# Pre-norm sum of squares on the tensor engine: from one fp32 matmul to a high/low pair of float32r matmuls, with new operand buffers and their set-up

A Trainium2 kernel in raw Bass, reviewed for correctness before it was run.

## The reference

~~~python
import jax, jax.numpy as jnp
from jax import lax
import numpy as np
D_MODEL = 1024
BATCH = 1
SEQ = 512
DEPTH = 2
N_MIXERS = 2
N_MLA_LAYERS = (DEPTH + 1) // 2
N_HGRN_LAYERS = DEPTH // 2
N_NORMS_PER_LAYER = 6
D_FF = 2816
MLA_HEADS = 8
QK_NOPE_DIM = 128
QK_ROPE_DIM = 64
V_HEAD_DIM = 128
Q_LORA_RANK = 256
KV_LORA_RANK = 128
ROPE_THETA = 10000.0
Q_BLOCK = 128
HGRN_HEADS = 8
HGRN_F_DIM = D_MODEL // HGRN_HEADS
HGRN_I_DIM = D_MODEL // HGRN_HEADS
CHUNK = 64
EPS = 1e-6
MAX_POS_OFFSET = 4096
kernel_name = "hybrid_mla_hgrn2_macaron_encoder"
def rmsnorm(x, gain):
    xf = x.astype(jnp.float32)
    y = xf * lax.rsqrt(jnp.mean(xf * xf, axis=-1, keepdims=True) + EPS)
    return (y * gain.astype(jnp.float32)).astype(x.dtype)
def swiglu(h, w_in, w_out):
    gate, up = jnp.split(h @ w_in, 2, axis=-1)
    return (jax.nn.silu(gate) * up) @ w_out
def rope_tables(positions, dtype):
    inv_freq = ROPE_THETA ** (-jnp.arange(0, QK_ROPE_DIM, 2, dtype=jnp.float32) / QK_ROPE_DIM)
    ang = positions.astype(jnp.float32)[..., None] * inv_freq
    return jnp.cos(ang).astype(dtype), jnp.sin(ang).astype(dtype)
def rope(t, cos, sin):
    t1, t2 = jnp.split(t, 2, axis=-1)
    return jnp.concatenate([t1 * cos - t2 * sin, t1 * sin + t2 * cos], axis=-1)
def mla(h, positions, w_in, q_norm, kv_norm, w_uq, w_ukv, w_o):
    B, S, _ = h.shape
    c_q, c_kv, k_r = jnp.split(h @ w_in, [Q_LORA_RANK, Q_LORA_RANK + KV_LORA_RANK], axis=-1)
    c_q = rmsnorm(c_q, q_norm)
    c_kv = rmsnorm(c_kv, kv_norm)
    q = (c_q @ w_uq).reshape(B, S, MLA_HEADS, QK_NOPE_DIM + QK_ROPE_DIM)
    q_nope, q_rope = jnp.split(q, [QK_NOPE_DIM], axis=-1)
    kv = (c_kv @ w_ukv).reshape(B, S, MLA_HEADS, QK_NOPE_DIM + V_HEAD_DIM)
    k_nope, v = jnp.split(kv, [QK_NOPE_DIM], axis=-1)
    cos, sin = rope_tables(positions, h.dtype)
    q_rope = rope(q_rope, cos[:, :, None], sin[:, :, None])
    k_rope = rope(k_r, cos, sin)
    scale = (QK_NOPE_DIM + QK_ROPE_DIM) ** -0.5
    nb = S // Q_BLOCK
    def to_blocks(t):
        return t.reshape(B, nb, Q_BLOCK, *t.shape[2:]).swapaxes(0, 1)
    def attend(blk):
        qn, qr = blk
        s = (jnp.einsum('bqhd,bkhd->bhqk', qn, k_nope)
             + jnp.einsum('bqhr,bkr->bhqk', qr, k_rope))
        p = jax.nn.softmax(s.astype(jnp.float32) * scale, axis=-1)
        return jnp.einsum('bhqk,bkhd->bqhd', p.astype(v.dtype), v)
    o = lax.map(attend, (to_blocks(q_nope), to_blocks(q_rope)))
    o = o.swapaxes(0, 1).reshape(B, S, MLA_HEADS * V_HEAD_DIM)
    return o @ w_o
def gated_chunk_scan(q, k, v, log_f):
    BB, S, H, DK = q.shape
    DV = v.shape[-1]
    n = S // CHUNK
    def to_chunks(t):
        return t.reshape(BB, n, CHUNK, H, t.shape[-1]).transpose(1, 0, 3, 2, 4)
    qc, kc, vc = to_chunks(q), to_chunks(k), to_chunks(v)
    bc = jnp.cumsum(to_chunks(log_f), axis=-2)
    lower = jnp.tril(jnp.ones((CHUNK, CHUNK), dtype=bool))[:, :, None]
    def step(state, inp):
        qt, kt, vt, bt = inp
        diff = jnp.where(lower, bt[:, :, :, None, :] - bt[:, :, None, :, :], -jnp.inf)
        scores = jnp.einsum('bhtd,bhsd,bhtsd->bhts', qt, kt, jnp.exp(diff))
        o = scores @ vt + jnp.einsum('bhtd,bhdv->bhtv', qt * jnp.exp(bt), state)
        b_last = bt[:, :, -1:, :]
        state = (jnp.exp(b_last[:, :, 0, :, None]) * state
                 + jnp.einsum('bhsd,bhsv->bhdv', kt * jnp.exp(b_last - bt), vt))
        return state, o
    state0 = jnp.zeros((BB, H, DK, DV), jnp.float32)
    _, o = lax.scan(step, state0, (qc, kc, vc, bc))
    return o.transpose(1, 0, 3, 2, 4).reshape(BB, S, H, DV)
def hgrn2(h, layer_idx, w_in, lower_bound, out_norm, w_o):
    B, S, _ = h.shape
    q, z_fw, z_bw, i, g = jnp.split(h @ w_in, 5, axis=-1)
    sm = jax.nn.softmax(lower_bound.astype(jnp.float32), axis=1)
    lb = (jnp.cumsum(sm, axis=1) - sm[:, :1])[:, layer_idx]
    lbb = lb[:, None, None, :]
    z = jnp.stack([z_fw, z_bw]).astype(jnp.float32)
    log_f = jnp.logaddexp(jnp.log(lbb), jnp.log1p(-lbb) + jax.nn.log_sigmoid(z))
    k = -jnp.expm1(log_f)
    q = jax.nn.silu(q).astype(jnp.float32)
    i = i.astype(jnp.float32)
    def heads(t):
        return t.reshape(*t.shape[:-1], HGRN_HEADS, t.shape[-1] // HGRN_HEADS)
    def flip(t):
        return t[:, ::-1]
    qq = jnp.concatenate([q, flip(q)], axis=0)
    ii = jnp.concatenate([i, flip(i)], axis=0)
    ff = jnp.concatenate([log_f[0], flip(log_f[1])], axis=0)
    kk = jnp.concatenate([k[0], flip(k[1])], axis=0)
    o = gated_chunk_scan(heads(qq), heads(kk), heads(ii), heads(ff))
    o = o[:B] + flip(o[B:])
    o = rmsnorm(o, out_norm.reshape(HGRN_HEADS, HGRN_I_DIM)) * heads(jax.nn.silu(g.astype(jnp.float32)))
    return o.reshape(B, S, D_MODEL).astype(h.dtype) @ w_o
def setup_inputs(seed: int = 0) -> dict:
    key = jax.random.key(seed)
    ks = jax.random.split(key, 15)
    def w(k, shape, fan_in):
        return jax.random.normal(k, shape, jnp.float32) * fan_in ** -0.5
    def gain(k, shape):
        return 1.0 + 0.05 * jax.random.normal(k, shape, jnp.float32)
    x = jax.random.normal(ks[0], (BATCH, SEQ, D_MODEL), jnp.float32)
    positions = (jnp.arange(SEQ, dtype=jnp.int32)[None, :]
                 + jax.random.randint(ks[1], (BATCH, 1), 0, MAX_POS_OFFSET, dtype=jnp.int32))
    norm_gains = gain(ks[2], (DEPTH, N_NORMS_PER_LAYER, D_MODEL))
    ffn_w_in = w(ks[3], (DEPTH, 2, D_MODEL, 2 * D_FF), D_MODEL)
    ffn_w_out = w(ks[4], (DEPTH, 2, D_FF, D_MODEL), D_FF)
    mla_w_in = w(ks[5], (N_MLA_LAYERS, D_MODEL, Q_LORA_RANK + KV_LORA_RANK + QK_ROPE_DIM), D_MODEL)
    mla_q_norm = gain(ks[6], (N_MLA_LAYERS, Q_LORA_RANK))
    mla_kv_norm = gain(ks[7], (N_MLA_LAYERS, KV_LORA_RANK))
    mla_w_uq = w(ks[8], (N_MLA_LAYERS, Q_LORA_RANK, MLA_HEADS * (QK_NOPE_DIM + QK_ROPE_DIM)), Q_LORA_RANK)
    mla_w_ukv = w(ks[9], (N_MLA_LAYERS, KV_LORA_RANK, MLA_HEADS * (QK_NOPE_DIM + V_HEAD_DIM)), KV_LORA_RANK)
    mla_w_o = w(ks[10], (N_MLA_LAYERS, MLA_HEADS * V_HEAD_DIM, D_MODEL), MLA_HEADS * V_HEAD_DIM)
    hgrn_w_in = w(ks[11], (N_HGRN_LAYERS, D_MODEL, 5 * D_MODEL), D_MODEL)
    hgrn_lower_bound = 0.1 * jax.random.normal(ks[12], (2, DEPTH, HGRN_HEADS * HGRN_F_DIM), jnp.float32)
    hgrn_out_norm = gain(ks[13], (N_HGRN_LAYERS, D_MODEL))
    hgrn_w_o = w(ks[14], (N_HGRN_LAYERS, D_MODEL, D_MODEL), D_MODEL)
    return {"x": x, "positions": positions, "norm_gains": norm_gains,
            "ffn_w_in": ffn_w_in, "ffn_w_out": ffn_w_out,
            "mla_w_in": mla_w_in, "mla_q_norm": mla_q_norm, "mla_kv_norm": mla_kv_norm,
            "mla_w_uq": mla_w_uq, "mla_w_ukv": mla_w_ukv, "mla_w_o": mla_w_o,
            "hgrn_w_in": hgrn_w_in, "hgrn_lower_bound": hgrn_lower_bound,
            "hgrn_out_norm": hgrn_out_norm, "hgrn_w_o": hgrn_w_o}
def reference(x, positions, norm_gains, ffn_w_in, ffn_w_out, mla_w_in, mla_q_norm, mla_kv_norm,
              mla_w_uq, mla_w_ukv, mla_w_o, hgrn_w_in, hgrn_lower_bound, hgrn_out_norm, hgrn_w_o):
    for l in range(DEPTH):
        g = norm_gains[l]
        x = x + 0.5 * rmsnorm(swiglu(rmsnorm(x, g[0]), ffn_w_in[l, 0], ffn_w_out[l, 0]), g[1])
        h = rmsnorm(x, g[2])
        j = l // N_MIXERS
        if l % N_MIXERS == 0:
            m = mla(h, positions, mla_w_in[j], mla_q_norm[j], mla_kv_norm[j],
                    mla_w_uq[j], mla_w_ukv[j], mla_w_o[j])
        else:
            m = hgrn2(h, l, hgrn_w_in[j], hgrn_lower_bound, hgrn_out_norm[j], hgrn_w_o[j])
        x = x + rmsnorm(m, g[3])
        x = x + 0.5 * rmsnorm(swiglu(rmsnorm(x, g[4]), ffn_w_in[l, 1], ffn_w_out[l, 1]), g[5])
    return x
_drawn_inputs = setup_inputs
def setup_inputs(seed=0):
    import zlib
    import numpy as np
    out = dict(_drawn_inputs(seed))
    spreads = {}
    factors = {'hgrn_lower_bound': 8.0}
    for name, (base, spread) in spreads.items():
        noise = np.random.default_rng([zlib.crc32(name.encode()), seed]).standard_normal(out[name].shape)
        drawn = base * np.exp(spread * noise) if base else spread * noise
        out[name] = __import__('jax').numpy.asarray(drawn.astype(out[name].dtype))
    for name, factor in factors.items():
        out[name] = (out[name] * factor).astype(out[name].dtype)
    return out
~~~

## The kernel before

This version passed the check below.

Parts that the change does not touch are left out, as marked.

~~~python
from contextlib import ExitStack, contextmanager
import numpy as np
import concourse.bass as bass
from concourse import mybir
F32 = mybir.dt.float32
F32R = mybir.dt.float32r
I32 = mybir.dt.int32
U32 = mybir.dt.uint32
ACT = mybir.ActivationFunctionType
ALU = mybir.AluOpType
AX = mybir.AxisListType.X
P = 128
D_MODEL, SEQ, DEPTH, D_FF = 1024, 512, 2, 2816
HEADS = 8
HALF = HEADS // 2
KB = D_MODEL // P
FB = D_FF // P
TB = SEQ // P
Q_RANK, KV_RANK, ROPE = 256, 128, 64
THETA = 10000.0
EPS = 1e-6
SCALE = float(P + ROPE) ** -0.5
N_NORMS = 6
TILE = 8 * P
DOWN_PARTS = (8, 8, 6)
SUB = 32
MASKED = (1, 2, 4, 8, 16)
N_MASKS = len(MASKED)
GAIN_COL = 0
QN_COL = DEPTH * N_NORMS * KB
KVN_COL = QN_COL + Q_RANK // P
ON_COL = KVN_COL + KV_RANK // P
LB_COL = ON_COL + HEADS
N_COLS = LB_COL + 2 * DEPTH * HEADS
C_IDENT, C_ONES = 0, P
C_FREQ = 2 * P
C_SIGN = C_FREQ + 1
C_MASK = C_SIGN + 1
N_CONST = C_MASK + N_MASKS * SUB
MLA_TILES = 5 + 2 + 1 + KB
MADE_TILES = 2
MADE_BLOCKS = 2 * HEADS
WHILE_ROOT_OF_MLA, WHILE_CHUNK_OF_MLA = 3, 10
TWO_PI = 2 * np.pi
PI_A = 6.28125
PI_B = float(np.float32(np.round((TWO_PI - PI_A) * 2**22) / 2**22))
PI_C = float(np.float32(TWO_PI - PI_A - PI_B))
PI_MAX = float(np.nextafter(np.float32(np.pi), np.float32(0)))
ROUND = 1.5 * 2**23
QUARTERS = 4
PAIR = HEADS // QUARTERS
N = PAIR * SEQ
CELLS = PAIR * TB
QUARTER_TILES = 5 * PAIR
Z_TILES = 2 * PAIR
SCORES = 1 + len(MASKED)
LEVELS_UP = 1 + 8
# ... lines 58 to 68 left out
UNIT_COUNT = unit_order()
UNITS = len(UNIT_COUNT)
N_CHUNK_SIGNALS = 5 * KB + 3 + KB
WHILE_LOADING, WHILE_ROOT, WHILE_CHUNK = 11, 1, 5
SUMMED_BY_PE = (0, 1, 2, 3)
RING = 4
ENTRY = 4
EXTRA = 2
UP_TILES, DOWN_TILES = 2 * FB, KB * len(DOWN_PARTS)
FFN_TILES = UP_TILES + DOWN_TILES
HGRN_TILES = QUARTERS * QUARTER_TILES + KB
HGRN_OUT = QUARTERS * QUARTER_TILES
LATE = (HGRN_OUT + RING, HGRN_OUT + RING + 1, HGRN_OUT + RING + 2)
TILES_OF = {"ffn": FFN_TILES, "mla": MLA_TILES, "hgrn": HGRN_TILES}
SUBLAYERS = [("ffn", 0, 0, 1), ("mla", 0, 2, 3), ("ffn", 1, 4, 5),
             ("ffn", 2, 6, 7), ("hgrn", 0, 8, 9), ("ffn", 3, 10, 11)]
PAIRS_FIRST = (ENTRY + EXTRA) // 2
UP_LOOPS = (UP_TILES - ENTRY - EXTRA) // RING
# ... lines 87 to 98 left out
TILE_SLOT = tile_slots()
def tiles_freed_for(n):
    earlier = [m for m in range(n) if TILE_SLOT[m] == TILE_SLOT[n]]
    return earlier[-1] + 1 if earlier else None
MLA_LORA = 3
MLA_UNITS = HEADS // 2 * TB
MLA_BANKS = ([0, 1, 4, 5, 6] + [(4, 5, 0, 1)[i % 4] for i in range(HEADS + HEADS)]
             + [i % 4 for i in range(HEADS)] + [4, 5, 6, 7, 0, 1, 4, 5])
MLA_Q, MLA_ROPE, MLA_V, MLA_OUT = (5 + i * HEADS for i in range(4))
GROUPS_BEFORE_MLA = UP_TILES + KB
LORA_STATISTICS = 3
GROUPS_OF = {"ffn": UP_TILES + KB, "mla": len(MLA_BANKS), "hgrn": HGRN_TILES}
# ... lines 111 to 129 left out
@contextmanager
def loop(engine, times, *rates, stream=None):
    before = [(count.base, count.more) for count, _ in rates]
    first = stream.tile if stream else 0
# ... lines 134 to 143 left out
        stream.tile = first + times * (stream.tile - first)
def build(nc, x, w_up, w_down, w_mla, w_turned, w_hgrn, columns, consts, positions, out):
    ctx = ExitStack()
    with ctx:
        def sb(name, shape, dt=F32):
            return ctx.enter_context(nc.sbuf_tensor(name, shape, dt))
        def sem(name):
            return ctx.enter_context(nc.semaphore(name))
        const = sb("const", [P, N_CONST])
        ident = const[:, C_IDENT:C_IDENT + P]
        ones = const[:, C_ONES:C_ONES + P]
        cols = sb("cols", [P, N_COLS])
        half_cols = sb("half_cols", [P, QN_COL])
        xt = sb("xt", [P, KB, SEQ])
        xg_hi = sb("xg_hi", [P, KB, SEQ], F32R)
        xg_lo = sb("xg_lo", [P, KB, SEQ], F32R)
        turned_raw = nc.alloc_sbuf_tensor_at("turned_raw", [P, 3, TILE], F32, offset=nc.sbuf_base - 3 * TILE * 4)
        y = sb("y", [P, KB, SEQ])
        sq = sb("sq", [P, 2, SEQ])
        sq_at = nc.sbuf_base - 2 * SEQ * 4
        keys_sum = nc.alloc_sbuf_tensor_at("keys_sum", [P, N], F32, offset=sq_at)
        o_first = nc.alloc_sbuf_tensor_at("o_first", [P, 2, SEQ], F32R, offset=sq_at)
        pos = sq[:, 0, :].bitcast(I32)
        sqsum = sb("sqsum", [P, SEQ])
        r_pre = sb("r_pre", [P, SEQ])
        root = sb("root", [P, 4 * TB])
        recip = sb("recip", [P, 4 * TB])
        rr_pre = sb("rr_pre", [P, TB])
        t_a = sb("t_a", [P, SEQ])
        t_b = sb("t_b", [P, SEQ])
        t_c = sb("t_c", [P, SEQ])
        t_d = sb("t_d", [P, SEQ])
        cos = sb("cos", [P, SEQ])
        sin = sb("sin", [P, SEQ])
        k_crossed = nc.alloc_sbuf_tensor_at("k_crossed", [P, N], F32, offset=nc.sbuf_base - 2 * SEQ * 4)
        eps = sb("eps", [P, 1])
        lb = sb("lb", [P, 2, HEADS])
        one_lb = sb("one_lb", [P, 2, HEADS])
        bound = r_pre[:, 0:6 * HEADS].rearrange("p (n d h) -> p n d h", n=3, d=2)
        att = sb("att", [P, 2, 4, 2])
        variance = sb("variance", [P, 3 * TB])
        def slab(name, size):
            sb(name, [P, size // 4])
            return nc.sbuf_base - size
        arena_bytes = 2 * FB * SEQ * 4
        arena_at = slab("arena", arena_bytes)
        ring_at = slab("ring", RING * 2 * TILE * 4)
        used = [0]
        def within(name, shape, dt=F32):
            size = int(np.prod(shape[1:])) * 4
            at, used[0] = used[0], used[0] + size
            assert used[0] <= arena_bytes, name
            return nc.alloc_sbuf_tensor_at(name, shape, dt, offset=arena_at + at)
        hid_hi = within("hid_hi", [P, FB, SEQ], F32R)
        hid_lo = within("hid_lo", [P, FB, SEQ], F32R)
# ... lines 199 to 226 left out
        def tile_slot(n, at):
            return (nc.alloc_sbuf_tensor_at(f"raw{n}", [P, TILE], F32, offset=at),
                    nc.alloc_sbuf_tensor_at(f"w_lo{n}", [P, TILE], F32R, offset=at),
                    nc.alloc_sbuf_tensor_at(f"w_hi{n}", [P, TILE], F32R, offset=at + 4 * TILE))
        slots = [tile_slot(n, ring_at + n * 8 * TILE) for n in range(RING)]
        slots += [tile_slot(RING + n, arena_at + arena_bytes - (EXTRA - n) * 8 * TILE) for n in range(EXTRA)]
        slots += [tile_slot(RING + EXTRA + n, arena_at + n * 8 * TILE) for n in range(len(LATE))]
        MADE = len(slots)
        slots += [tile_slot(MADE + n, made_at + n * 8 * TILE) for n in range(MADE_TILES)]
        raw, w_lo, w_hi = zip(*slots)
        psum = ctx.enter_context(nc.psum_tensor("psum", [P, 8, SEQ], F32))
        STAT, WIDE = 2, 3
        LORA_STAT, LORA_WIDE = 7, (0, 1)
        SCORE, TURN, PV = 4, 0, 2
        ENTRY_BANKS = (0, 1, 4, 5, 6, 7)
        IDLE_BANK = 7
        FINAL_BANKS = (0, 4, 5, 6, 7)
        LONG_RING = (0, 1, 4, 5)
        MASKED_BANK, FIFTH_BANK, UNIT_BANKS = 6, 6, (7, 2)
        TAIL_BANKS = 3, UNIT_BANKS[UNITS % 2]
        cols_in = sem("cols_in")
        const_in = sem("const_in")
        turned_in = sem("turned_in")
        block_made = sem("block_made")
# ... lines 251 to 265 left out
        pre_sq = sem("pre_sq")
        pre_summed = sem("pre_summed")
        lora_sq = sem("lora_sq")
        stat_done = sem("stat_done")
        root_done = sem("root_done")
        recip_made = sem("recip_made")
# ... lines 272 to 350 left out
        def _(sp):
            stream = Stream()
            tile = Count()
            def load(src, blocks=8, after=None):
                if after is not None:
                    sp.wait_ge(w_free, after)
# ... lines 357 to 371 left out
            for j in range(0, KB, 2):
                load(w_up[0, j // 2])
                for k in (j, j + 1):
                    sp.dma_start(xt[:, k, :], x[k]).then_inc(x_in[k], 16)
            sp.dma_start(const[:, :], consts).then_inc(const_in, 16)
            for n in range(EXTRA):
                load(w_up[0, ENTRY + n])
# ... lines 379 to 417 left out
        def _(pool):
            stream = Stream()
            hi = Count()
            def split(blocks=8):
# ... lines 422 to 424 left out
                pool.tensor_tensor(w_lo[slot][:, 0:n], raw[slot][:, 0:n],
                                   w_hi[slot][:, 0:n].bitcast(F32), ALU.subtract).then_inc(w_ready, 1)
            def skip(n):
                hi.more += n
                stream.tile += n
            for s, (kind, _, _, _) in enumerate(SUBLAYERS):
# ... lines 431 to 442 left out
                elif kind == "mla":
                    for n in range(MADE_TILES):
                        pool.wait_ge(made_hi, n + 1)
                        pool.tensor_tensor(w_lo[MADE + n][:, :], raw[MADE + n][:, :], w_hi[MADE + n][:, :].bitcast(F32),
                                           ALU.subtract).then_inc(made_ready, 1)
                    for _ in range(ENTRY + EXTRA, MLA_TILES):
                        split()
# ... lines 450 to 455 left out
        def _(pe):
# ... lines 457 to 468 left out
            closed = [True]
            bank_of_last = [None]
            def mm3(ps, w, hi, lo, start, stop):
                slot, at, n = w
# ... lines 473 to 486 left out
            def tile_before_is_free(instruction):
                if not closed[0]:
                    instruction.then_inc(w_free, 1)
                closed[0] = False
# ... lines 491 to 499 left out
            def next_bank(ring):
# ... lines 501 to 503 left out
                return psum[:, bank_of_last[0], :]
            def group_into(ps, slot, hi, lo, middle=None, later=None):
                for k in range(KB):
                    first, last = mm3(ps, (slot, k * P, P), hi[:, k, :], lo[:, k, :], k == 0, k == KB - 1)
# ... lines 508 to 522 left out
                with loop(pe, n // len(ring), (ready, len(ring)), (bank_free, len(ring)), stream=stream):
                    for _ in ring:
                        group(xg_hi, xg_lo, ring)
            def post_statistics():
                pe.wait_ge(sq_added, added.next(KB - 1))
                for b in range(TB):
                    first = pe.matmul(psum[:, STAT, b:b + 1], sqsum[:, b * P:(b + 1) * P], ones[:, 0:1],
                                      start=b == 0, stop=False, skip_group_check=True)
                    if b == 0:
                        close(first)
                pe.wait_ge(sq_ready, squared.next(KB))
                for b in range(TB):
                    last = pe.matmul(psum[:, STAT, b:b + 1], sq[:, (KB - 1) % 2, b * P:(b + 1) * P], ones[:, 0:1],
                                     start=False, stop=b == TB - 1, skip_group_check=True)
                last.then_inc(stat_done, 1)
                last_bank.append(bank_of_last[0])
            def pre_statistics():
                pe.wait_ge(const_in, 16)
                pe.wait_ge(pre_summed, summed.next())
                for b in range(TB):
                    last = pe.matmul(psum[:, STAT, b:b + 1], sqsum[:, b * P:(b + 1) * P], ones[:, 0:1],
                                     start=True, stop=True)
                last.then_inc(stat_done, 1)
            def pre_sums():
                pe.wait_ge(const_in, 16)
                pe.wait_ge(pre_summed, summed.next())
                pe.matmul(psum[:, WIDE, :], ones, sqsum[:, :], start=True, stop=True).then_inc(stat_done, 1)
            def keep_clock(times, src=const):
                for _ in range(times):
                    pe.matmul(psum[:, IDLE_BANK, 0:2 * P], src[:, 0:P], src[:, 0:2 * P], start=True, stop=True)
            def widen(at=0, bank=WIDE):
                for b in range(TB):
                    column = recip[:, at + b:at + b + 1].to_broadcast([P, P])
                    last = pe.transpose(psum[:, bank, b * P:(b + 1) * P], column, ident)
                last.then_inc(wide_done, 1)
            def last_chunk_of_three(tiles, banks):
                k = KB - 1
                at = slice(k * P, k * P + P)
                def high(g):
                    return pe.matmul(banks[g], w_hi[tiles[g]][:, at], xg_hi[:, k, :], start=False, stop=False)
                def low_weights(g):
                    return pe.matmul(banks[g], w_lo[tiles[g]][:, at], xg_hi[:, k, :], start=False, stop=False)
                def low_chunk(g):
                    return pe.matmul(banks[g], w_hi[tiles[g]][:, at], xg_lo[:, k, :], start=False, stop=True)
                high(0)
                low_weights(0)
                high(1)
                low_weights(1)
                pe.wait_ge(chunk_ready, chunk.next())
                low_chunk(0).then_inc(group_done, 1)
                high(2).then_inc(w_free, 1)
# ... lines 574 to 614 left out
            def first_entry():
# ... lines 616 to 624 left out
                def low_chunks(c, begin=0, end=ENTRY):
                    if not begin:
                        pe.wait_ge(chunk_ready, chunk.next())
                    for g in range(begin, end):
# ... lines 629 to 677 left out
            def ffn(s):
                entry((0, 0, 0, 2) if s else None)
                for g in range(ENTRY + 1, ENTRY + EXTRA):
                    group_into(open_entry_group(g), open_tile(by_dve=True), xg_hi, xg_lo)
# ... lines 682 to 713 left out
            def mla():
# ... lines 715 to 719 left out
                def lora_statistics():
                    pe.wait_ge(lora_sq, MLA_LORA)
                    for n, src in enumerate((sq[:, 0, :], sq[:, 1, :], t_c[:, :])):
                        for b in range(TB):
                            col = b if n < 2 else TB + b
                            last = pe.matmul(psum[:, LORA_STAT, col:col + 1], src[:, b * P:(b + 1) * P], ones[:, 0:1],
                                             start=n == 0 and b == 0, stop=n == 2 and b == TB - 1, skip_group_check=True)
                    last.then_inc(stat_done, 1)
                def widen_lora():
                    pe.wait_ge(recip_made, recips.next(2))
# ... lines 730 to 850 left out
            def hgrn():
# ... lines 852 to 967 left out
                def o_statistics(n, heads, bank):
# ... lines 969 to 971 left out
                    for h in heads:
                        for b in range(TB):
                            last = pe.matmul(psum[:, bank, h * TB + b:h * TB + b + 1], o_sq[:, h, b * P:(b + 1) * P],
                                             ones[:, 0:1], start=True, stop=True)
                    last.then_inc(stat_done, 1)
                def widen_o(n, h, bank):
                    if h and bank == TAIL_BANKS[0]:
# ... lines 979 to 1124 left out
            def carry(n, j):
                pe.matmul(psum[:, FINAL_BANKS[n], :], ident, xt[:, j, :], start=True, stop=False)
            def add(n, j):
                pe.wait_ge(y_scaled, n + 1)
                pe.matmul(psum[:, FINAL_BANKS[n], :], ident, y[:, j, :], start=False, stop=True).then_inc(x_summed, 1)
# ... lines 1130 to 1139 left out
        def _(act):
# ... lines 1141 to 1164 left out
            def take_root(parts, bank=STAT):
                act.wait_ge(stat_done, stat.next())
                for at, n, width in parts:
                    last = act.activation(root[:, at:at + n], psum[:, bank, at:at + n], ACT.Sqrt,
# ... lines 1169 to 1208 left out
            def enter_end():
                act.wait_ge(stat_done, stat.next())
                act.activation(sqsum[:, :], psum[:, WIDE, :], ACT.Sqrt, bias=eps[:, :],
                               scale=1.0 / D_MODEL).then_inc(root_done, 1)
                hi_part()
            def silu_gate():
                act.wait_ge(drained, out_of_psum.next())
                act.activation(t_c[:, :], t_a[:, :], ACT.Silu).then_inc(silu_done, 1)
                out_of_psum.more += 1
            def angles():
# ... lines 1219 to 1262 left out
            def mla():
# ... lines 1264 to 1290 left out
                act.wait_ge(wide_done, wide.next(3))
                act.activation(r_pre[:, :], psum[:, WIDE, :], ACT.Copy).then_inc(r_ready, 1)
                hi_part()
                hi_part()
# ... lines 1295 to 1531 left out
        def _(dve):
# ... lines 1533 to 1545 left out
            step = Count()
            group_n, entry_n, fifth, listed = [0], [0], [None], [False]
            def bank():
                n = group_n[0]
# ... lines 1550 to 1560 left out
                dve.reciprocal(recip[:, at:at + n], root[:, at:at + n]).then_inc(recip_made, 1)
            def post_norm():
                reciprocals(TB)
                dve.wait_ge(wide_done, wide.next())
            def gains_of(s, j):
                post = SUBLAYERS[s][3]
                return (half_gain if SUBLAYERS[s][0] == "ffn" else gain)(post, j)
            def normed(j):
                dve.tensor_tensor(t_a[:, :], y[:, j, :], psum[:, WIDE, :], ALU.mult).then_inc(dve_step, 1)
                dve.wait_ge(dve_step, step.next())
            def residual(j, gains):
                dve.scalar_tensor_tensor(xt[:, j, :], t_a[:, :], gains, xt[:, j, :], ALU.mult, ALU.add).then_inc(chunk_new, 1)
                dve.wait_ge(chunk_new, new.next())
            def low_part(j, pre):
                dve.wait_ge(chunk_hi, chunk_h.next())
                dve.scalar_tensor_tensor(xg_lo[:, j, :], xt[:, j, :], gain(pre, j),
                                         xg_hi[:, j, :].bitcast(F32), ALU.mult, ALU.subtract).then_inc(chunk_ready, 1)
                chunk.more += 1
            def split(s, t):
                n = sum(TILES_OF[kind] for kind, _, _, _ in SUBLAYERS[:s]) + t
                slot = TILE_SLOT[n]
                dve.wait_ge(hi_made, n + 1)
                dve.tensor_tensor(w_lo[slot][:, :], raw[slot][:, :], w_hi[slot][:, :].bitcast(F32),
                                  ALU.subtract).then_inc(lo_made, 1)
            def add_squares():
                dve.wait_ge(pre_sq, pre_squared.next(KB))
                half = KB // 2
                while half > 1:
                    dve.tensor_tensor(y[:, 0:half, :], y[:, 0:half, :], y[:, half:2 * half, :], ALU.add).then_inc(dve_step, 1)
                    dve.wait_ge(dve_step, step.next())
                    half //= 2
                dve.tensor_tensor(sqsum[:, :], y[:, 0, :], y[:, 1, :], ALU.add).then_inc(pre_summed, 1)
            def enter_chunks(s, pre):
                if s:
                    post_norm()
                    normed(0)
                    residual(0, gains_of(s - 1, 0))
                split_after = KB - 2 if not s else KB - 1 if SUBLAYERS[s][0] == "mla" else 2
                for j in range(KB):
                    if s and j + 1 < KB:
                        normed(j + 1)
                    if j == 2 and SUBLAYERS[s][0] == "mla":
                        dve.wait_ge(block_made, len(range(0, MADE_BLOCKS, 4)))
                    low_part(j, pre)
                    if j == split_after:
                        split(s, ENTRY - 1)
                    if s and j + 1 < KB:
                        residual(j + 1, gains_of(s - 1, j + 1))
                group_n[0] = 0
                listed[0] = SUBLAYERS[s][0] == "mla"
            def enter_end(s):
                split(s, ENTRY)
                add_squares()
                split(s, ENTRY + 1)
                dve.wait_ge(root_done, root_t.next())
                dve.reciprocal(r_pre[:, :], sqsum[:, :]).then_inc(r_ready, 1)
                fifth[0] = HGRN_OUT + RING if SUBLAYERS[s][0] == "hgrn" else None
                entry_n[0] = ENTRY + EXTRA
                dve.wait_ge(r_ready, r.next())
# ... lines 1620 to 1623 left out
            def hidden_block(f):
                scaled(t_a[:, :])
                scaled(t_b[:, :])
                dve.wait_ge(silu_done, silu.next())
# ... lines 1628 to 1631 left out
                dve.tensor_tensor(hid_lo[:, f, :], t_d[:, :], hid_hi[:, f, :].bitcast(F32),
                                                ALU.subtract).then_inc(hidden_ready, 1)
                dve.wait_ge(hidden_ready, hidden.next())
            def output_projection(between=()):
                for j in range(KB):
# ... lines 1637 to 1641 left out
                    if j == KB - 1:
                        dve.wait_ge(drained, out_of_psum.count)
                        break
                    dve.wait_ge(sq_ready, squared.next())
                    src = sq[:, j % 2, :]
                    if j == 0:
                        dve.tensor_copy(sqsum[:, :], src).then_inc(sq_added, 1)
                        dve.wait_ge(sq_added, added.next())
                    else:
                        dve.tensor_tensor(sqsum[:, :], sqsum[:, :], src, ALU.add).then_inc(sq_added, 1)
                        dve.wait_ge(sq_added, added.next())
                    if j == 1 and between:
                        between()
            def ffn(s):
                for f in range(PAIRS_FIRST):
                    hidden_block(f)
                with loop(dve, UP_LOOPS, (done, 4), (out_of_psum, 4), (silu, 2), (hidden, 2), (step, 4)) as i:
                    for n in range(2):
                        hidden_block(i * 2 + (PAIRS_FIRST + n))
                hidden_block(FB - 1)
                if s == 0:
                    setup()
                output_projection(setup_rest if s == 0 else ())
            def mla(s):
                add_squares()
                split(s, ENTRY)
                for j in range(MLA_LORA):
                    dve.wait_ge(lora_sq, j + 1)
                    done.more += 1
                    dve.tensor_copy(lora[:, j, :], bank()).then_inc(drained, 1)
                    dve.wait_ge(drained, out_of_psum.next())
                reciprocals(TB)
                dve.scalar_tensor_tensor(variance[:, 0:TB], root[:, 0:TB], EPS, root[:, 0:TB], ALU.mult, ALU.mult).then_inc(dve_step, 1)
                dve.wait_ge(dve_step, step.next())
                dve.wait_ge(stat_done, LORA_STATISTICS)
                dve.scalar_tensor_tensor(variance[:, TB:2 * TB], psum[:, LORA_STAT, 0:TB], 1.0 / Q_RANK,
                                         variance[:, 0:TB], ALU.mult, ALU.add)
                dve.scalar_tensor_tensor(variance[:, 2 * TB:3 * TB], psum[:, LORA_STAT, TB:2 * TB], 1.0 / KV_RANK,
                                         variance[:, 0:TB], ALU.mult, ALU.add).then_inc(lora_var, 1)
                reciprocals(2 * TB, TB)
                for j in range(MLA_LORA):
                    if j != 1:
                        dve.wait_ge(wide_done, wide.next())
                    dve.tensor_tensor(lora[:, j, :], lora[:, j, :], psum[:, LORA_WIDE[j // 2], :], ALU.mult).then_inc(chunk_new, 1)
                    dve.wait_ge(chunk_new, new.next())
                for j in range(MLA_LORA):
                    dve.wait_ge(chunk_hi, chunk_h.next())
                    col = (QN_COL + j) if j < 2 else KVN_COL
                    dve.scalar_tensor_tensor(lora_lo[:, j, :], lora[:, j, :], cols[:, col:col + 1],
                                             lora_hi[:, j, :].bitcast(F32), ALU.mult, ALU.subtract).then_inc(chunk_ready, 1)
                    chunk.more += 1
                wide.more += 1
                dve.wait_ge(r_ready, r.next())
                scaled(t_a[:, :])
                scaled(t_b[:, :])
                split(s, ENTRY + 1)
# ... lines 1698 to 1707 left out
                def low_drain(n, hi, lo):
                    dve.wait_ge(head_hi, n)
                    done.more += 1
                    dve.tensor_tensor(lo, bank(), hi.bitcast(F32), ALU.subtract).then_inc(drained, 1)
                    dve.wait_ge(drained, out_of_psum.next())
                for h in range(HEADS):
                    low_drain(h + 1, q_hi[:, h, :], q_lo[:, h, :])
                    if h == 1:
                        own_step(dve.tensor_tensor(t_a[:, :], t_a[:, :], cos[:, :], ALU.mult))
                    elif h == 3:
                        own_step(dve.tensor_tensor(t_b[:, :], t_b[:, :], sin[:, :], ALU.mult))
                    elif h == 5:
                        dve.tensor_tensor(t_c[:, :], t_a[:, :], t_b[:, :], ALU.add).then_inc(k_rotated, 1)
                        dve.wait_ge(k_rotated, 1)
                for j in range(HEADS // 2):
# ... lines 1723 to 1725 left out
                    if j == 0:
                        dve.wait_ge(k_twice_made, 1)
                        dve.tensor_tensor(k_twice_lo[:, :], t_c[:, :], k_twice_hi[:, :].bitcast(F32),
                                          ALU.subtract).then_inc(k_twice_made, 1)
                def stack_lo(pair):
                    for n in range(2):
                        dve.wait_ge(q_stack_hi, 2 * pair + n + 1)
                        rows, others = slice(ROPE * n, ROPE * n + ROPE), slice(ROPE - ROPE * n, 2 * ROPE - ROPE * n)
                        dve.tensor_tensor(q_stack[others, pair % 2, n, :], q_rope[rows, pair, :],
                                          q_stack[rows, pair % 2, n, :].bitcast(F32), ALU.subtract).then_inc(q_stack_made, 1)
                crossed_part = (t_d, t_a, t_b, t_d)
                def rotated(j):
                    dve.tensor_tensor(q_rope[:, j, :], q_rope[:, j, :], crossed_part[j][:, :], ALU.add).then_inc(q_rotated, 1)
                    dve.wait_ge(q_rotated, j + 1)
                for j in range(HEADS // 2):
# ... lines 1741 to 1747 left out
                def maxima(i):
                    for n in range(2):
                        dve.wait_ge(s_done, 2 * i + n + 1)
                        top = att[:, i % 2, 0, n:n + 1]
                        own_step(dve.reduce_max(top, psum[:, SCORE + 2 * (i % 2) + n, :], AX))
                        dve.tensor_scalar(att[:, i % 2, 1, n:n + 1], top, -SCALE, None, ALU.mult).then_inc(max_done, 1)
                        dve.wait_ge(max_done, 2 * i + n + 1)
                def normalised(i):
                    for n in range(2):
                        dve.wait_ge(exp_done, 2 * i + n + 1)
                        total, inverse = att[:, i % 2, 2, n:n + 1], att[:, i % 2, 3, n:n + 1]
                        own_step(dve.reciprocal(inverse, total))
                        dve.tensor_scalar(prob[:, i % 2, n, :], prob[:, i % 2, n, :], inverse, None,
                                          ALU.mult).then_inc(prob_ready, 1)
                        dve.wait_ge(prob_ready, 2 * i + n + 1)
                def heads_out(i):
# ... lines 1764 to 1768 left out
                    dve.tensor_tensor(xg_lo[:, 2 * pair:2 * pair + 2, at], ps,
                                      xg_hi[:, 2 * pair:2 * pair + 2, at].bitcast(F32), ALU.subtract).then_inc(o_made, 1)
                    dve.wait_ge(o_made, i + 1)
                for j in range(1, HEADS, 2):
# ... lines 1773 to 1791 left out
            def hgrn(s):
# ... lines 1793 to 1802 left out
                def first_level(n):
                    dve.wait_ge(gate_ready, Z_TILES * (n + 1))
                    both = k_lev[n % 2]
                    dve.tensor_tensor(keys_sum[:, :], both[:, 0, :], both[:, 1, :], ALU.add).then_inc(keys_summed, 1)
                    dve.wait_ge(taken, queries_taken(n))
                    for d in range(2):
# ... lines 1809 to 1847 left out
                def o_low(head):
                    dve.wait_ge(chunk_hi, chunk_h.next())
                    hi, lo = (xg_hi[:, head, :], xg_lo[:, head, :]) if head else (o_first[:, 0, :], o_first[:, 1, :])
                    dve.tensor_tensor(lo, y[:, head, :], hi.bitcast(F32), ALU.subtract).then_inc(chunk_ready, 1)
                    chunk.more += 1
                t = ENTRY + EXTRA
# ... lines 1854 to 1965 left out
            def setup():
# ... lines 1967 to 1969 left out
                freq = const[:, C_FREQ:C_FREQ + 1]
                dve.tensor_scalar(t_c[:, :], t_c[:, :], freq, None, ALU.mult).then_inc(dve_step, 1)
                dve.wait_ge(dve_step, step.next())
                dve.tensor_scalar(t_d[:, :], t_c[:, :], 1.0 / TWO_PI, ROUND, ALU.mult, ALU.add).then_inc(dve_step, 1)
                dve.wait_ge(dve_step, step.next())
                dve.tensor_scalar(t_d[:, :], t_d[:, :], ROUND, None, ALU.subtract).then_inc(dve_step, 1)
                dve.wait_ge(dve_step, step.next())
                for part in (PI_A, PI_B, PI_C):
                    dve.scalar_tensor_tensor(t_c[:, :], t_d[:, :], -part, t_c[:, :], ALU.mult, ALU.add).then_inc(dve_step, 1)
                    dve.wait_ge(dve_step, step.next())
                dve.tensor_scalar(t_a[:, :], t_c[:, :], PI_MAX, -PI_MAX, ALU.min, ALU.max).then_inc(dve_step, 1)
                dve.wait_ge(dve_step, step.next())
                dve.tensor_scalar(t_c[:, :], t_c[:, :], np.pi / 2, None, ALU.add).then_inc(dve_step, 1)
                dve.wait_ge(dve_step, step.next())
                dve.tensor_scalar(t_d[:, :], t_c[:, :], PI_MAX, -TWO_PI, ALU.is_gt, ALU.mult).then_inc(dve_step, 1)
                dve.wait_ge(dve_step, step.next())
                dve.tensor_tensor(t_c[:, :], t_c[:, :], t_d[:, :], ALU.add).then_inc(dve_step, 1)
                dve.wait_ge(dve_step, step.next())
                dve.tensor_scalar(t_b[:, :], t_c[:, :], PI_MAX, -PI_MAX, ALU.min, ALU.max).then_inc(dve_step, 1)
# ... lines 1989 to 1992 left out
                dve.wait_ge(dve_step, step.next())
                dve.tensor_tensor(weight[0], logits[:, 0], top, ALU.subtract).then_inc(dve_step, 1)
                dve.wait_ge(dve_step, step.next())
                dve.tensor_tensor(weight[1], logits[:, 1], top, ALU.subtract).then_inc(setup_done, 1)
            def setup_rest():
                weight, top = [bound[:, 1 + l] for l in range(DEPTH)], bound[:, 0]
                dve.wait_ge(angle_made, 1)
                dve.tensor_scalar(sin[:, :], sin[:, :], const[:, C_SIGN:C_SIGN + 1], None, ALU.mult).then_inc(dve_step, 1)
                dve.wait_ge(dve_step, step.next())
                dve.tensor_tensor(top, weight[0], weight[1], ALU.add).then_inc(dve_step, 1)
                dve.wait_ge(dve_step, step.next())
                dve.reciprocal(top, top).then_inc(dve_step, 1)
                dve.wait_ge(dve_step, step.next())
                for l in range(DEPTH):
                    dve.tensor_tensor(weight[l], weight[l], top, ALU.mult).then_inc(dve_step, 1)
                    dve.wait_ge(dve_step, step.next())
                dve.tensor_tensor(lb[:, :, :], weight[0], weight[1], ALU.add).then_inc(dve_step, 1)
                dve.wait_ge(dve_step, step.next())
                dve.tensor_tensor(lb[:, :, :], lb[:, :, :], weight[0], ALU.subtract).then_inc(dve_step, 1)
                dve.wait_ge(dve_step, step.next())
                dve.tensor_scalar(one_lb[:, :, :], lb[:, :, :], -1.0, 1.0, ALU.mult, ALU.add).then_inc(dve_step, 1)
                dve.wait_ge(dve_step, step.next())
            dve.memset(t_a[:, 0:2 * P], 0.0).then_inc(zeros_made, 1)
            dve.wait_ge(cols_in, 16)
            dve.memset(eps[:, :], EPS).then_inc(dve_step, 1)
            dve.wait_ge(dve_step, step.next())
            dve.tensor_scalar(half_cols[:, :], cols[:, 0:QN_COL], 0.5, None, ALU.mult).then_inc(dve_step, 1)
            dve.wait_ge(dve_step, step.next())
            for s, (kind, _, pre, _) in enumerate(SUBLAYERS):
                enter_chunks(s, pre)
                if kind != "mla":
                    enter_end(s)
                if kind == "ffn":
                    ffn(s)
                elif kind == "mla":
                    mla(s)
                else:
                    hgrn(s)
            post_norm()
            last = len(SUBLAYERS) - 1
            for j in SUMMED_BY_PE:
                dve.scalar_tensor_tensor(y[:, j, :], y[:, j, :], gains_of(last, j), psum[:, WIDE, :],
                                         ALU.mult, ALU.mult).then_inc(y_scaled, 1)
            for j in range(len(SUMMED_BY_PE), KB):
                normed(j)
                residual(j, gains_of(last, j))
def shape_constants():
    c = np.zeros((P, N_CONST), np.float32)
    c[:, C_IDENT:C_IDENT + P] = np.eye(P)
# ... lines 2042 to 2044 left out
    c[:, C_FREQ] = np.tile(freq, P // half)
    c[:, C_SIGN] = np.tile(np.repeat([-1.0, 1.0], half), P // ROPE)
    s, t = np.arange(P)[:, None] % SUB, np.arange(SUB)[None, :]
    for n, m in enumerate(MASKED):
        mask = (s // (2 * m) == t // (2 * m)) & (s // m != t // m)
# ... lines 2050 to 2084 left out
def kernel(**inputs):
# ... lines 2086 to 2089 left out
    handles = [nc.dram_tensor(name, v.shape, mybir.dt.from_np(v.dtype), kind="ExternalInput").ap()
               for name, v in arrays.items()]
    out = nc.dram_tensor("out", (KB, P, SEQ), F32, kind="ExternalOutput").ap()
# ... lines 2093 to 2096 left out
~~~

## The change

The broadcast sum of squares that opens each FFN and HGRN sublayer was one fp32 matmul of `ones` against `sqsum`. It now runs as two float32r matmuls accumulated in the `WIDE` bank. DVE splits the partial sum into a rounded high part and the remainder, as the kernel already does for weights and activations, so accuracy is kept at a cheaper matmul rate. The high part borrows the space of `r_pre`, the low part overwrites `sqsum` in place, and a small float32r tile of ones is made once at the start. MLA keeps the fp32 sum, because its statistics use `sqsum` as a matmul operand in `pre_statistics`.

~~~diff
--- before.py
+++ after.py
@@ -164,9 +164,12 @@
         keys_sum = nc.alloc_sbuf_tensor_at("keys_sum", [P, N], F32, offset=sq_at)
         o_first = nc.alloc_sbuf_tensor_at("o_first", [P, 2, SEQ], F32R, offset=sq_at)
         pos = sq[:, 0, :].bitcast(I32)
         sqsum = sb("sqsum", [P, SEQ])
+        sqsum_lo = nc.alloc_sbuf_tensor_at("sqsum_lo", [P, SEQ], F32R, offset=nc.sbuf_base - SEQ * 4)
         r_pre = sb("r_pre", [P, SEQ])
+        sqsum_hi = nc.alloc_sbuf_tensor_at("sqsum_hi", [P, SEQ], F32R, offset=nc.sbuf_base - SEQ * 4)
+        ones_r = sb("ones_r", [P, P], F32R)
         root = sb("root", [P, 4 * TB])
         recip = sb("recip", [P, 4 * TB])
         rr_pre = sb("rr_pre", [P, TB])
         t_a = sb("t_a", [P, SEQ])
@@ -543,11 +546,11 @@
                     last = pe.matmul(psum[:, STAT, b:b + 1], sqsum[:, b * P:(b + 1) * P], ones[:, 0:1],
                                      start=True, stop=True)
                 last.then_inc(stat_done, 1)
             def pre_sums():
-                pe.wait_ge(const_in, 16)
                 pe.wait_ge(pre_summed, summed.next())
-                pe.matmul(psum[:, WIDE, :], ones, sqsum[:, :], start=True, stop=True).then_inc(stat_done, 1)
+                pe.matmul(psum[:, WIDE, :], ones_r[:, :], sqsum_hi[:, :], start=True, stop=False)
+                pe.matmul(psum[:, WIDE, :], ones_r[:, :], sqsum_lo[:, :], start=False, stop=True).then_inc(stat_done, 1)
             def keep_clock(times, src=const):
                 for _ in range(times):
                     pe.matmul(psum[:, IDLE_BANK, 0:2 * P], src[:, 0:P], src[:, 0:2 * P], start=True, stop=True)
             def widen(at=0, bank=WIDE):
@@ -1581,16 +1584,23 @@
                 slot = TILE_SLOT[n]
                 dve.wait_ge(hi_made, n + 1)
                 dve.tensor_tensor(w_lo[slot][:, :], raw[slot][:, :], w_hi[slot][:, :].bitcast(F32),
                                   ALU.subtract).then_inc(lo_made, 1)
-            def add_squares():
+            def add_squares(split_sum=True):
                 dve.wait_ge(pre_sq, pre_squared.next(KB))
                 half = KB // 2
                 while half > 1:
                     dve.tensor_tensor(y[:, 0:half, :], y[:, 0:half, :], y[:, half:2 * half, :], ALU.add).then_inc(dve_step, 1)
                     dve.wait_ge(dve_step, step.next())
                     half //= 2
-                dve.tensor_tensor(sqsum[:, :], y[:, 0, :], y[:, 1, :], ALU.add).then_inc(pre_summed, 1)
+                if not split_sum:
+                    dve.tensor_tensor(sqsum[:, :], y[:, 0, :], y[:, 1, :], ALU.add).then_inc(pre_summed, 1)
+                    return
+                dve.tensor_tensor(sqsum[:, :], y[:, 0, :], y[:, 1, :], ALU.add).then_inc(dve_step, 1)
+                dve.wait_ge(dve_step, step.next())
+                dve.tensor_copy(sqsum_hi[:, :], sqsum[:, :]).then_inc(dve_step, 1)
+                dve.wait_ge(dve_step, step.next())
+                dve.tensor_tensor(sqsum_lo[:, :], sqsum[:, :], sqsum_hi[:, :].bitcast(F32), ALU.subtract).then_inc(pre_summed, 1)
             def enter_chunks(s, pre):
                 if s:
                     post_norm()
                     normed(0)
@@ -1662,9 +1672,9 @@
                 if s == 0:
                     setup()
                 output_projection(setup_rest if s == 0 else ())
             def mla(s):
-                add_squares()
+                add_squares(split_sum=False)
                 split(s, ENTRY)
                 for j in range(MLA_LORA):
                     dve.wait_ge(lora_sq, j + 1)
                     done.more += 1
@@ -2013,8 +2023,9 @@
                 dve.tensor_scalar(one_lb[:, :, :], lb[:, :, :], -1.0, 1.0, ALU.mult, ALU.add).then_inc(dve_step, 1)
                 dve.wait_ge(dve_step, step.next())
             dve.memset(t_a[:, 0:2 * P], 0.0).then_inc(zeros_made, 1)
             dve.wait_ge(cols_in, 16)
+            dve.tensor_scalar(ones_r[:, :], t_a[:, 0:P], 1.0, None, ALU.add)
             dve.memset(eps[:, :], EPS).then_inc(dve_step, 1)
             dve.wait_ge(dve_step, step.next())
             dve.tensor_scalar(half_cols[:, :], cols[:, 0:QN_COL], 0.5, None, ALU.mult).then_inc(dve_step, 1)
             dve.wait_ge(dve_step, step.next())
~~~

## The check

The check is the build for the chip, then a run in the instruction-level simulator with its race detector on. The run must end, and the outputs must be finite and agree with the reference within bounds. The ways it can end:

A. it passes
B. a data race: two accesses to the same memory (SBUF, PSUM or DRAM) that nothing orders, a PSUM bank conflict among them
C. a semaphore race: a wait that different increments can meet, or an increment or clear that is not ordered with a wait and can change what the wait sees
D. deadlock or hang: instructions wait on each other for ever, whether the build finds the cycle, the simulator stops, or the run times out
E. NaN or inf turns up in an output or on the way
F. wrong values: finite, but they differ from the reference by more than the check allows
G. a read of memory that was never written or still holds another tile's data, or an access out of bounds
H. the build refuses the kernel: no space, an operand or instruction that the hardware rules do not allow, or a check of the builder such as low-precision accumulation
I. the chip stops the program with an error

## The review, before the run

**Set-up of `ones_r` (least trusted).** The start of the DVE program is now:

- `dve.memset(t_a[:, 0:2 * P], 0.0).then_inc(zeros_made, 1)`
- `dve.wait_ge(cols_in, 16)`
- `dve.tensor_scalar(ones_r[:, :], t_a[:, 0:P], 1.0, None, ALU.add)`

The third line reads the 128 columns that the first has just written. The only wait between them is on `cols_in`, which a DMA raises and which says nothing about the memset. The memset increments `zeros_made`, and DVE does not wait on it here.

The Trainium skill's page "VectorE: DVE Perf Modes" says the drain between DVE operations does not make a same-engine read-after-write safe. It reports stale tails when no semaphore or other operation stands between. A wait is a sequencer instruction, so no DVE operation intervenes here.

The rest of the kernel follows that rule. `normed` waits on `dve_step` before `residual` reads `t_a`. `own_step` stands between a reciprocal and its use. Each halving in `add_squares` waits. This pair is the exception. In simulated time the memset probably ends long before the columns arrive, but no edge orders the two accesses.

**Removed `const_in` wait.** `pre_sums` no longer reads `const`, so its own wait can go. In sublayer 0, however, that wait may also have covered later readers.

- `post_statistics` reads `ones` after waiting only on `sq_added` and `sq_ready`.
- `widen` reads `ident` with no wait on `const_in`.
- DVE's `setup` reads `const[:, C_FREQ:C_FREQ + 1]`. It was covered through PE's `stat_done`, then ACT's `root_done`.

The remaining visible wait, in `pre_statistics`, belongs to the MLA statistics and comes after sublayer 0. Unless a line left out orders them, these reads are unordered against the constants' DMA. This is a second route to the same class.

**`sqsum_hi` over `r_pre`.** DVE's `tensor_copy` writes it, PE reads it, and DVE's reciprocal later overwrites it. The chain is `pre_summed`, second matmul, `stat_done`, ACT Sqrt, `root_done`, reciprocal. It is closed. The previous sublayer's visible `r_pre` uses finish well before `pre_sq` reaches its count. `bound` lives in `r_pre` only during sublayer 0's set-up, after this use.

**`sqsum_lo` over `sqsum`.** The subtract works in place at equal offsets, as `w_lo` over `raw` already does. ACT's Sqrt into `sqsum` waits for `stat_done`, which the last matmul raises, and PE completes in order. Safe.

**Split steps.** The final add, the copy and the subtract are each separated by a `dve_step` wait. Safe.

**`ones_r` to PE.** It carries no increment of its own, but later DVE operations raise `pre_summed`. In-order completion covers it, as it does for `variance`.

**Counts.** `pre_summed` rises once per call in both branches. The two extra `dve_step` increments have two `step.next()` waits and lie outside any `loop`. `stat_done` still rises once. No deadlock or semaphore race is visible.

**MLA.** `split_sum=False` leaves full fp32 data in `sqsum` for `pre_statistics`. Correct.

**PSUM.** Both matmuls write 512 fp32 columns of `WIDE`, first with start and then with stop. The bank's user order is unchanged.

**Space.** The visible tensors come to about 211,900 bytes per partition before the change. `ones_r` adds 512, giving about 212,400. The limit is 212,992 if 208 KiB is usable, with a little lost to padding. It is tight but fits unless lines left out allocate more outside the arena.

**Dtypes and numerics.** Both operands of each matmul are F32R and are written through F32R outputs. Ones are exact, and high plus low recovers the sum almost to fp32. `ones_r` is fully written before use.

Chances: A 13%, B 78%, C 1%, D 1%, E 1%, F 1%, G 1%, H 4%, I 0%.

Forecast: B.

## The result

The version failed with a data race.

~~~text
RaceCondition: Single-core race (core 0)
READ(t_a) without proper synchronization with prior op WRITE(t_a) which is DVE instruction #1, but this READ is only synchronized with DVE instructions through #0.
Prior Instruction I-9989 : DVE Memset out=[dt.float32@t_a_set:[[512, 128], [1, 256]]] mode=Const constant=0  update:S[zeros_made]++1
Current Instruction I-9991 : DVE TensorScalarPtr wait:S[cols_in]>=16 out=[dt.float32r@ones_r_set:[[128, 128], [1, 128]]] in=[dt.float32@t_a_set:[[512, 128], [1, 128]], 1] op0=AluOpType.add reverse0=False op1=AluOpType.bypass reverse1=False apply_transpose=False is_tensor_scalar_addr=False is_scalar_tensor_tensor=False is_tensor_tensor_scan=False negate_second_output=False 
~~~

## The repair

A later version passed the same check. Against the failing version:

~~~diff
--- before.py
+++ after.py
@@ -2018,18 +2018,19 @@
                     dve.wait_ge(dve_step, step.next())
                 dve.tensor_tensor(lb[:, :, :], weight[0], weight[1], ALU.add).then_inc(dve_step, 1)
                 dve.wait_ge(dve_step, step.next())
                 dve.tensor_tensor(lb[:, :, :], lb[:, :, :], weight[0], ALU.subtract).then_inc(dve_step, 1)
                 dve.wait_ge(dve_step, step.next())
                 dve.tensor_scalar(one_lb[:, :, :], lb[:, :, :], -1.0, 1.0, ALU.mult, ALU.add).then_inc(dve_step, 1)
                 dve.wait_ge(dve_step, step.next())
             dve.memset(t_a[:, 0:2 * P], 0.0).then_inc(zeros_made, 1)
             dve.wait_ge(cols_in, 16)
+            dve.wait_ge(zeros_made, 1)
             dve.tensor_scalar(ones_r[:, :], t_a[:, 0:P], 1.0, None, ALU.add)
             dve.memset(eps[:, :], EPS).then_inc(dve_step, 1)
             dve.wait_ge(dve_step, step.next())
             dve.tensor_scalar(half_cols[:, :], cols[:, 0:QN_COL], 0.5, None, ALU.mult).then_inc(dve_step, 1)
             dve.wait_ge(dve_step, step.next())
             for s, (kind, _, pre, _) in enumerate(SUBLAYERS):
                 enter_chunks(s, pre)
                 if kind != "mla":
                     enter_end(s)
~~~

## Why

**The fault.** Three lines at the head of the DVE program decide it:

- `dve.memset(t_a[:, 0:2 * P], 0.0).then_inc(zeros_made, 1)`
- `dve.wait_ge(cols_in, 16)`
- `dve.tensor_scalar(ones_r[:, :], t_a[:, 0:P], 1.0, None, ALU.add)`

The memset writes columns 0 to 255 of `t_a`. The new instruction reads columns 0 to 127 of it, so all it reads are bytes the memset has just written. Both run on DVE in program order, but neither the checker nor the rest of the DVE code shown takes program order on one engine as ordering a write before a read.

The only wait between the two is `cols_in`, which becomes the read's own `wait:S[cols_in]>=16` in the message. In the name and in the code shown it belongs to the arrival of `cols`; the memset raises `zeros_made`. Reaching 16 on `cols_in` therefore tells DVE nothing about the memset.

**How the message arises.** The memset is "DVE instruction #1". The read is "only synchronized with DVE instructions through #0", so no wait up to that point had covered instruction #1. The checker therefore reports `READ(t_a)` against `WRITE(t_a)`. Before the change no such read stood here: the next DVE instructions were the memset of `eps` and the scaling of `cols`, and neither reads `t_a`.

**The repair.** One line is added, `dve.wait_ge(zeros_made, 1)`, before the read. In the code shown only the memset raises `zeros_made`, and it does so on completion, so the value 1 means that the zeros have been written. The wait cannot block for ever, because the memset comes earlier in DVE's own order and waits for nothing shown. It supplies the missing order itself, so it is a cure and does not merely quiet the checker. The old `cols_in` wait stays for the later read of `cols` and plays no part in the cure.

**What the passing run settles.** The repair touches nothing else. It leaves the following as they were, so none of them fails this check:

- the float32r pair of matmuls and its numerics;
- `sqsum_hi` over `r_pre` and `sqsum_lo` over `sqsum`;
- the added 512 bytes per partition for `ones_r`;
- `ones_r` written without an increment of its own and read by PE after `pre_summed`;
- the removed `pe.wait_ge(const_in, 16)` in `pre_sums`.

**What it does not settle.** The run does not show which line now covers the constants' DMA for PE and DVE in sublayer 0; that may be a line left out. It also does not show how far apart in time the memset and the read were in the failing version. The checker reports missing order, and no wrong value was printed.

Another way out would be to fill `ones_r` from `const` after a wait on `const_in`, which needs no read of `t_a` (not run).

## On a chip

Harm is possible in principle: the Trainium skill's page "VectorE: DVE Perf Modes" states that a DVE operation may read stale what the previous one wrote when no semaphore stands between, and a stale `t_a` would spoil `ones_r` and every later sum made with it. It is unlikely here, because the read is held until `cols` has arrived by DMA and takes the first 128 of the 256 columns, while the page's measured stale columns in a copy were the last few written. No chip run is shown.

## The review in hindsight

The forecast was right, and so was the place. The deciding step was to ask which semaphore the memset raises and whether DVE waits on it: "The memset increments `zeros_made`, and DVE does not wait on it here." It did not let the `cols_in` wait count as an order merely because it stood between the two lines, and it noted that a wait is no DVE operation.

The second suspicion, the removed `const_in` wait, was offered as "a second route to the same class". The repaired version leaves that wait out and passes, so for this check it was no fault. The review had tied it to lines left out, which was the proper reserve. The checks marked safe (the two overlays, the counts, MLA, the space) are all consistent with the passing run.

## What to carry to other kernels

When a change reuses a buffer that an earlier instruction of the same engine has just filled, name the semaphore that the writer raises and look for a wait on that very semaphore before the read. A wait on some other semaphore in between may delay the read, but it gives no order with respect to the writer unless that semaphore's increment is itself ordered after the writer's completion. Small set-up lines at the head of an engine's program need the same check as the main loop: here the new matmul path held, and the line that prepared its constant failed.
